# A change to a kernel

A Trainium2 kernel in Tile. Each change is traced through the code before it is run; then its result is given, and at the end why.

## The inputs

From the reference program:

~~~python
D_MODEL = 2048
BATCH = 1
SEQ = 256
DEPTH = 1
EPS = 1e-6
SSD_WIDTH = D_MODEL // 2
SSD_HEAD_DIM = 64
SSD_HEADS = SSD_WIDTH // SSD_HEAD_DIM
SSD_GROUPS = 2
SSD_STATE = 128
SSD_CONV = 4
SSD_CHUNK = 128
ATT_WIDTH = D_MODEL - SSD_WIDTH
ATT_HEAD_DIM = 128
ATT_HEADS = ATT_WIDTH // ATT_HEAD_DIM
ATT_KV_HEADS = 4
IDX_HEADS = 16
IDX_HEAD_DIM = 64
IDX_TOPK_MAX = 256
Q_BLOCK = 128
D_FF = 4 * D_MODEL
MIX_WIDTH = SSD_WIDTH + ATT_WIDTH
DT_COL_SCALE = 0.1
N_Z = SSD_WIDTH
N_BC = SSD_GROUPS * SSD_STATE
CONV_CH = SSD_WIDTH + 2 * N_BC
N_DT = SSD_HEADS
N_Q = ATT_HEADS * ATT_HEAD_DIM
N_KV = ATT_KV_HEADS * ATT_HEAD_DIM
N_QI = IDX_HEADS * IDX_HEAD_DIM
N_KI = IDX_HEAD_DIM
N_WI = IDX_HEADS
IN_SIZES = (N_Z, CONV_CH, N_DT, N_Q, N_KV, N_KV, N_QI, N_KI, N_WI)
IN_WIDTH = N_Z + CONV_CH + N_DT + N_Q + 2 * N_KV + N_QI + N_KI + N_WI
kernel_name = "hymba_ssd_dsa_hybrid"
_drawn_inputs = setup_inputs
def setup_inputs(seed: int = 0) -> dict:
    key = jax.random.key(seed)
    ks = jax.random.split(key, 20)
    f32 = jnp.float32
    nrm = lambda k, shape, s: jax.random.normal(k, shape, f32) * s
    gain = lambda k, shape: 1.0 + 0.02 * jax.random.normal(k, shape, f32)
    x = jax.random.normal(ks[0], (BATCH, SEQ, D_MODEL), f32)
    col_scale = jnp.ones((IN_WIDTH,), f32).at[N_Z + CONV_CH:N_Z + CONV_CH + N_DT].set(DT_COL_SCALE)
    w_in = nrm(ks[1], (DEPTH, D_MODEL, IN_WIDTH), D_MODEL ** -0.5) * col_scale
    conv_w = nrm(ks[2], (DEPTH, SSD_CONV, CONV_CH), SSD_CONV ** -0.5)
    conv_b = nrm(ks[3], (DEPTH, CONV_CH), 0.01)
    u = jax.random.uniform(ks[4], (DEPTH, SSD_HEADS), f32)
    dt0 = jnp.exp(u * (jnp.log(0.1) - jnp.log(0.001)) + jnp.log(0.001))
    dt_bias = dt0 + jnp.log(-jnp.expm1(-dt0))
    a_log = jnp.log(jax.random.uniform(ks[5], (DEPTH, SSD_HEADS), f32, 1.0, 16.0))
    d_skip = 1.0 + 0.1 * jax.random.normal(ks[6], (DEPTH, SSD_HEADS), f32)
    return {
        "x": x,
        "g_mix": gain(ks[7], (DEPTH, D_MODEL)),
        "w_in": w_in,
        "conv_w": conv_w,
        "conv_b": conv_b,
        "dt_bias": dt_bias,
        "a_log": a_log,
        "d_skip": d_skip,
        "g_ssd": gain(ks[8], (DEPTH, SSD_WIDTH)),
        "g_q": gain(ks[9], (DEPTH, ATT_HEAD_DIM)),
        "g_k": gain(ks[10], (DEPTH, ATT_HEAD_DIM)),
        "g_kidx": gain(ks[11], (DEPTH, IDX_HEAD_DIM)),
        "w_out": nrm(ks[12], (DEPTH, MIX_WIDTH, D_MODEL), MIX_WIDTH ** -0.5),
        "g_mlp": gain(ks[13], (DEPTH, D_MODEL)),
        "w_up": nrm(ks[14], (DEPTH, D_MODEL, D_FF), D_MODEL ** -0.5),
        "w_down": nrm(ks[15], (DEPTH, D_FF, D_MODEL), D_FF ** -0.5),
    }
def setup_inputs(seed=0):
    import zlib
    import numpy as np
    out = dict(_drawn_inputs(seed))
    spreads = {}
    factors = {'conv_b': 7.509, 'g_ssd': 4.752, 'g_q': 8.0, 'g_k': 8.0, 'g_kidx': 4.74, 'g_mlp': 3.415}
    for name, (base, spread) in spreads.items():
        noise = np.random.default_rng([zlib.crc32(name.encode()), seed]).standard_normal(out[name].shape)
        drawn = base * np.exp(spread * noise) if base else spread * noise
        out[name] = __import__('jax').numpy.asarray(drawn.astype(out[name].dtype))
    for name, factor in factors.items():
        out[name] = (out[name] * factor).astype(out[name].dtype)
    return out
~~~

## The kernel

This version passes the check below. Parts that the changes do not touch are left out, as marked.

~~~python
from contextlib import ExitStack
import numpy as np
import concourse.bass as bass
import concourse.tile as tile
from concourse import mybir
from concourse._compat import with_exitstack
F32 = mybir.dt.float32
F32R = mybir.dt.float32r
I32 = mybir.dt.int32
AF = mybir.ActivationFunctionType
OP = mybir.AluOpType
AX = mybir.AxisListType
P = 128
D = 2048
T = 256
NB = T // P
KT = D // P
DFF = 8192
EPS = 1e-6
NEG = -3.0e38
TAKEN = -3.4e38
MASKED = -1.0e30
TOPK = 64
HP = 600
WARM = 9
WB = 5
RB = 4
SPARE = 64
SHIFT = 16
SHIFT_W = 32
RUN = 4
STEP = 16
CUTS = {(0, 0): 320, (2, 1): 144, (4, 0): 160, (6, 1): 160, (8, 0): 160}
FIRST_W = 32
Z0, XBC0, DT0, Q0, K0, V0, QI0, KI0, WI0, END = (
    0, 1024, 2560, 2576, 3600, 4112, 4624, 5648, 5712, 5728)
M0W = 304
IN_BLOCKS = [
    ("k", [(K0, V0)]),
    ("m0", [(KI0, END), (DT0, Q0), (V0, V0 + 208)]),
    ("qi", [(QI0, KI0)]),
# ... lines 42 to 48 left out
PAIRED = ("qi", "xbc")
VC = {}
# ... lines 51 to 54 left out
NVC = _at
VR = {}
# ... lines 57 to 60 left out
NVR = _at
@with_exitstack
def hymba_kernel(ctx: ExitStack, tc: tile.TileContext, xn, xt, w_in, w_out, w_up, w_down, vcol, vrow, out):
    nc = tc.nc
    ctx.enter_context(tc.manual_schedule(engines={nc.tensor.engine}))
    keep = ctx.enter_context(tc.tile_pool(name="keep", bufs=1))
    wts = ctx.enter_context(tc.tile_pool(name="wts", bufs=1))
    small = ctx.enter_context(tc.tile_pool(name="small", bufs=2))
    ps = ctx.enter_context(tc.tile_pool(name="ps", bufs=4, space=bass.MemoryType.PSUM))
    mid_stack = ExitStack()
    mid = mid_stack.enter_context(tc.tile_pool(name="mid", bufs=1))
    u4 = dict(tag="u4", bufs=6)
    u2 = dict(tag="u2", bufs=6)
    Y = dict(k=20, q=8, cb=11, pv=3, gate0=10, gate1=7, res=3, rr=16, conv=9, sc=2, dec=3, y=3)
    tasks = []
    done = set()
    def advance(t):
        try:
            t[1] = next(t[0])
        except StopIteration:
            tasks.remove(t)
            done.add(t[2])
    def spawn(task, name):
        tasks.append([task, 0, name])
        advance(tasks[-1])
    def step():
        for t in list(tasks):
            if isinstance(t[1], int) and t[1] > 0:
                t[1] -= 1
            elif not isinstance(t[1], str) or t[1] in done:
                advance(t)
    def need(name):
        while name not in done:
            step()
    def vcp(name, i=0):
        return vc[:, VC[name] + i:VC[name] + i + 1]
    def operands(src, n, load=None, shift=0, parts=2):
        pitch = (n + 63) // 64 * 64
        with tc.high_priority(offset=HP):
            raw = wts.tile([P, parts, pitch], F32, name="raw", tag="raw", bufs=RB)
            both = wts.tile([P, 2 * parts * pitch + SPARE], F32R, name="w2", tag="w2", bufs=WB)
            hi, lo = (both[:, shift + i * parts * pitch:shift + (i + 1) * parts * pitch]
                      .rearrange("p (k c) -> p k c", k=parts)[:, :, :n] for i in range(2))
            src = src.rearrange("p (k c) -> p k c", k=parts)
            step = parts if load is None else 1
            for i in range(0, parts, step):
                s = slice(i, i + step)
                nc.sync.dma_start(raw[:, s, :n], src[:, s])
                if load is not None:
                    load()
                nc.scalar.copy(hi[:, s], raw[:, s, :n])
                nc.vector.tensor_tensor(lo[:, s], raw[:, s, :n], hi[:, s].bitcast(F32), op=OP.subtract)
        return hi, lo
    other = []
    def interrupted(kind):
        yes = any(o != kind for o in other)
        other.clear()
        return yes
    def mp(name):
        other.append(name)
        return ps.tile([P, 512], F32, name=name, tag="mid")
    def accumulator():
        return ps.tile([P, 512], F32, name="acc", tag="acc")
    def walk(a):
        return a.rearrange("p (c k i) -> p k c i", k=STEP // RUN, i=RUN)
    def product(src, n, left, load=None, tail=None, cuts={(0, 0): 320}):
        acc = [accumulator(), accumulator()]
        last = KT if tail is None else KT - 4
        if not interrupted("product") or n != 512:
            cuts = {}
        def part(kt, out, b, wh, wl, new=False):
            s = slice(b * P, (b + 1) * P)
            ah, al = left(kt)
            go = walk if out.shape[-1] == n else (lambda a: a)
            at = [0, cuts[kt, b], n] if (kt, b) in cuts else [0, out.shape[-1]]
            for i, j in zip(at, at[1:]):
                nc.tensor.matmul(go(out[:, i:j]), ah[:, s], go(wh[:, i:j]), start=(new or kt == 0) and i == 0, stop=False,
                                 skip_group_check=True)
            nc.tensor.matmul(go(out), al[:, s], go(wh), start=False, stop=False, skip_group_check=True)
            nc.tensor.matmul(go(out), ah[:, s], go(wl), start=False, stop=(kt == KT - 1), skip_group_check=True)
        kept = []
        for kt in range(KT):
            if kt % 2 == 0:
                hi, lo = operands(src[kt // 2], n, load, SHIFT)
            wh, wl = hi[:, kt % 2], lo[:, kt % 2]
            if kt < last:
                for b in range(NB):
                    part(kt, acc[b][:, :n], b, wh, wl)
            else:
                kept.append((kt, wh, wl))
            step()
        if tail is not None:
            for kt, wh, wl in kept:
                part(kt, acc[0], 0, wh, wl)
            tail(0, slice(0, n), acc[0], True)
            c = slice(0, n // 2)
            for kt, wh, wl in kept:
                part(kt, acc[1][:, c], 1, wh[:, c], wl[:, c])
            tail(1, c, acc[1][:, c], True)
            c = slice(n // 2, n)
            tail(1, c, acc[1][:, c], False)
            rest = mp("acc_t")[:, c]
            for i, (kt, wh, wl) in enumerate(kept):
                part(kt, rest, 1, wh[:, c], wl[:, c], i == 0)
            tail(1, c, rest, True)
        other.append("product")
        return acc
    def product_t(src, right):
        acc = accumulator().rearrange("p (c t) -> p c t", c=2)
        for i in range(4):
            hi, lo = operands(src[i], 1024, shift=SHIFT, parts=1)
            c = i % 2
            for k in range(8):
                kt = 8 * (i // 2) + k
                x = right(kt)
                s = slice(k * P, (k + 1) * P)
                todo = [(hi, 0, 0, T), (lo, 0, 0, T), (hi, 0, T, T)]
                if interrupted("narrow"):
                    todo[:1] = [(hi, 0, 0, P), (hi, P, P, T - P)]
                for j, (w, at, fr, n) in enumerate(todo):
                    nc.tensor.matmul(acc[:, c, at:at + n], w[:, 0, s], x[:, fr:fr + n], start=(i + k + j == 0),
                                     stop=(i >= 2 and k == 7 and j == len(todo) - 1), skip_group_check=True)
                if k % 4 == 3:
                    step()
        other.append("narrow")
        return acc
    def product_w(src, right):
        acc = [accumulator(), accumulator()]
        for i in range(4):
            hi, lo = operands(src[i], 1024, shift=SHIFT_W, parts=1)
            out = acc[i % 2]
            for k in range(8):
                x = right(8 * (i // 2) + k)
                s = slice(k * P, (k + 1) * P)
                todo = [(hi, 0, 2 * T), (lo, 0, T)]
                if interrupted("wide"):
                    todo[:1] = [(hi, 0, FIRST_W), (hi, FIRST_W, 2 * T - FIRST_W)]
                for j, (w, at, n) in enumerate(todo):
                    nc.tensor.matmul(walk(out[:, at:at + n]), w[:, 0, s], walk(x[:, at:at + n]),
                                     start=(i < 2 and k + j == 0), stop=(i >= 2 and k == 7 and j == len(todo) - 1),
                                     skip_group_check=True)
                if k % 4 == 3:
                    step()
        other.append("wide")
        return acc
    ones = keep.tile([P, P], F32, name="ones")
    nc.gpsimd.memset(ones, 1.0)
    warm = small.tile([P, 1], F32, name="warm")
    nc.scalar.activation(warm, ones[:, :1], AF.Exp)
    pt = ps.tile([P, 512], F32, name="ps_w", tag="mid")
    for i in range(WARM):
        nc.tensor.matmul(pt[:, :P], ones, ones, start=True, stop=True)
    vc = keep.tile([P, NVC], F32, name="vc")
    keep.tile([P, 48], F32, name="gap0")
    hx = keep.tile([P, KT, 2 * T], F32R, name="hx")
    keep.tile([P, 16], F32, name="gap1")
    room = keep.tile([P, 4096], F32, name="room", tag="xr")
    x_done = []
    n_done = []
    ss1 = keep.tile([P, NB, 4], F32, name="ss1")
    def load_x():
        kt = len(x_done)
        if kt % 2 == 0:
            x_done.append(mid.tile([P, 2, T], F32, name="xT", **u4))
            nc.sync.dma_start(x_done[-1], xt[:, kt:kt + 2, :])
        else:
            x_done.append(x_done[-1])
        xT = x_done[-1][:, kt % 2, :]
        if kt == 0:
            nc.scalar.dma_start(vc, vcol)
        nc.scalar.activation(hx[:, kt, :T], xT, AF.Copy, scale=vcp("g_mix", kt))
        nc.vector.scalar_tensor_tensor(hx[:, kt, T:], xT, vcp("g_mix", kt), hx[:, kt, :T].bitcast(F32),
                                       op0=OP.mult, op1=OP.subtract)
    def load_n():
        n_done.append(None)
        if len(n_done) % 2 == 0 and len(n_done) <= 8:
            j = len(n_done) // 2 - 1
            t = mid.tile([P, NB, 512], F32, name="xrow", **u4)
            nc.sync.dma_start(t, xn[:, :, 512 * j:512 * j + 512])
            for b in range(NB):
                nc.scalar.activation(t[:, b, :], t[:, b, :], AF.Square, accum_out=ss1[:, b, j:j + 1])
    def h_left(kt):
        return hx[:, kt, :T], hx[:, kt, T:]
    in_off = {}
    off = 0
    for name, cols in IN_BLOCKS:
        n = sum(b - a for a, b in cols)
        in_off[name] = (off, n)
        off += n * D
    def in_block(name, load=None):
        o, n = in_off[name]
        src = w_in[o:o + n * D].rearrange("(g p c) -> g p c", g=8, p=P)
        return product(src, n, h_left, load)
    def in_pair(name, i):
        o = in_off[name][0] + i * 256 * D
        return product_t(w_in[o:o + 256 * D].rearrange("(h p c) -> h p c", h=4, p=P), lambda kt: hx[:, kt, :])
    first_of_all = tc.high_priority()
    first_of_all.__enter__()
    jp = keep.tile([P, P], I32, name="jp")
    nc.gpsimd.iota(jp, pattern=[[1, P]], base=0, channel_multiplier=-1)
    ident = keep.tile([P, P], F32, name="ident")
    nc.vector.tensor_scalar(ident, jp, 0.0, None, op0=OP.is_equal)
    le = keep.tile([P, P], F32, name="le")
    nc.vector.tensor_scalar(le, jp, 0.0, None, op0=OP.is_ge)
    gt = keep.tile([P, P], F32, name="gt")
    nc.vector.tensor_scalar(gt, jp, 0.0, None, op0=OP.is_lt)
    gtr = keep.tile([P, P], F32R, name="gtr")
    nc.vector.tensor_copy(gtr, gt)
    neg = keep.tile([P, T], F32, name="neg")
# ... lines 270 to 272 left out
    def rsqrt(dst, src, scale, name, v=nc.vector):
        shape = list(src.shape)
        h = small.tile(shape, F32, name=f"rx_{name}", tag="rx")
        v.tensor_scalar(h, src, 0.5 * scale, 0.5 * EPS, op0=OP.mult, op1=OP.add)
        y = small.tile(shape, I32, name=f"ry_{name}", tag="ry")
        v.tensor_scalar(y, h.bitcast(I32), -0.5, float(0x5F3759DF - (1 << 22) - (1 << 31)), op0=OP.mult, op1=OP.add)
        yf = y.bitcast(F32)
        t = small.tile(shape, F32, name=f"rt_{name}", tag="rt")
        for it in range(3):
            v.tensor_tensor(t, yf, yf, op=OP.mult)
            v.tensor_tensor(t, t, h, op=OP.mult)
            v.tensor_scalar(t, t, 1.5, None, op0=OP.subtract)
            v.tensor_tensor(dst if it == 2 else yf, t, yf, op=OP.mult)
    rstd = keep.tile([P, NB], F32, name="rstd")
    rrow = mid.tile([P, T], F32, name="rrow")
    vr = keep.tile([P, 48], F32, name="vr")
    def stats():
        nc.sync.dma_start(vr, vrow)
        sst1 = small.tile([P, NB], F32, name="sst1", tag="sst1")
        nc.vector.tensor_reduce(out=sst1, in_=ss1, axis=AX.X, op=OP.add)
        rsqrt(rstd, sst1, 1.0 / D, "x", nc.vector)
        done.add("rstd")
        dg = mid.tile([P, NB, P], F32, name="dg", **u2)
        for b in range(NB):
            nc.vector.tensor_scalar(dg[:, b, :], ident, rstd[:, b:b + 1], None, op0=OP.mult)
        yield Y["rr"]
        pt = mp("ps_r")
        for b in range(NB):
            nc.tensor.matmul(pt[:, b * P:(b + 1) * P], ones, dg[:, b, :], start=True, stop=True)
        nc.scalar.copy(rrow, pt[:, :T])
    def evac(dst, src, b):
        nc.scalar.activation(dst, src, AF.Copy, scale=rstd[:, b:b + 1])
    xdt = room[:, :2048].rearrange("p (c x) -> p c x", c=NB)
    v = room[:, 2048:3072].rearrange("p (c x) -> p c x", c=NB)
    kT = room[:, 3072:].rearrange("p (h k) -> p h k", h=4)
    def transposes(src, n, name):
        pt = mp(f"pt_{name}")
        for i in range(n):
            nc.tensor.transpose(pt[:, i * P:(i + 1) * P], src[:, i * P:(i + 1) * P], ident)
        return pt
    def head_norm(acc, dst, gain, name):
        if name[0] != "k":
            yield "rstd"
        s4 = small.tile([P, NB, 4], F32, name="s4", tag="s4")
        r4 = small.tile([P, NB, 4], F32, name="r4", tag="r4")
        src = []
        for b in range(NB):
            t = mid.tile([P, 512], F32, name="qn", **u2)
            src.append(t)
            if name[0] == "k":
                nc.scalar.copy(t, acc[b])
            else:
                evac(t, acc[b], b)
            sq = mid.tile([P, 512], F32, name="sq", **u2)
            nc.scalar.activation(sq, t, AF.Square)
            nc.vector.tensor_reduce(out=s4[:, b, :], in_=sq.rearrange("p (h d) -> p h d", h=4), axis=AX.X, op=OP.add)
        if name[0] == "k":
            yield "rstd"
# ... lines 331 to 335 left out
        for b in range(NB):
            s3 = src[b].rearrange("p (h d) -> p h d", h=4)
            nc.vector.tensor_tensor(s3, s3, r4[:, b, :, None].to_broadcast([P, 4, P]), op=OP.mult)
        yield Y[name[0]]
        for b in range(NB):
            p = transposes(src[b], 4, name)
            nc.scalar.activation(dst[b], p.rearrange("p (h t) -> p h t", h=4), AF.Copy, scale=gain)
            yield 0
    sm = [mid.tile([P, 96], F32, name=f"sm{b}") for b in range(NB)]
    kss = keep.tile([P, NB], F32, name="kss")
    krs = keep.tile([P, NB], F32, name="krs")
    kih = mid.tile([P, T], F32R, name="kih")
    kil = mid.tile([P, 2, T], F32R, name="kil")
    qis = []
    wis = mid.tile([P, NB, 16], F32, name="wis")
    def index_keys():
        for b in range(NB):
            j = small.tile([P, 64], F32, name="kj", tag="kj")
# ... lines 354 to 356 left out
        for b in range(NB):
            kd.append(mid.tile([P, 2, 64], F32, name=f"kd{b}", **u2))
# ... lines 359 to 371 left out
    def index_queries(acc):
        st = mid.tile([P, 4, T], F32R, name="qis", **u4)
        qis.append(st)
        s4 = st.rearrange("p (c r) t -> p c r t", r=2)
        for i in range(2):
            s, o = slice(64 * i, 64 * i + 64), slice(64 - 64 * i, 128 - 64 * i)
            nc.scalar.copy(s4[s, :, i, :], acc[s])
            nc.vector.tensor_tensor(s4[o, :, i, :], acc[s], s4[s, :, i, :].bitcast(F32), op=OP.subtract)
    def row(n, w=16):
        return vr[:, VR[n]:VR[n] + w]
    dt = mid.tile([P, NB, 16], F32, name="dt")
    adt = mid.tile([P, NB, 16], F32, name="adt")
    adh = mid.tile([P, NB, 16], F32R, name="adh")
    adl = mid.tile([P, NB, 16], F32R, name="adl")
    dst_ = mid.tile([P, 16], F32, name="dstate")
    eac = mid.tile([P, 16], F32, name="eac")
    def rates():
        ea = mid.tile([P, 16], F32, name="ea")
        nc.scalar.activation(ea, row("a_log"), AF.Exp)
        e = mid.tile([P, NB, 16], F32, name="sp_e")
        for b in range(NB):
            nc.vector.tensor_tensor(dt[:, b, :], sm[b][:, 80:96], row("dt_bias"), op=OP.add)
        na = mid.tile([P, NB, 16], F32, name="sp_a")
        nc.vector.scalar_tensor_tensor(na, dt, -1.0, dt, op0=OP.mult, op1=OP.max)
        nc.scalar.activation(e, na, AF.Exp, scale=-1.0)
        s = mid.tile([P, NB, 16], F32, name="sp_s")
# ... lines 398 to 400 left out
        u = mid.tile([P, NB, 16], F32, name="sp_u")
        nc.vector.tensor_tensor(u, s, s, op=OP.mult)
        pl = mid.tile([P, NB, 16], F32, name="sp_p")
# ... lines 404 to 419 left out
    amask = mid.tile([P, NB, T], F32, name="amask")
    def choose(b):
        nk = (b + 1) * P
        sc = mid.tile([P, T], F32, name=f"sc{b}", tag="sc", bufs=2)
        first = True
        for g in range(4):
# ... lines 426 to 430 left out
            for r in range(2):
                rl = mid.tile([P, 2, T], F32, name="rl", **u2)
# ... lines 433 to 441 left out
        for it in range(TOPK // 8):
            m8 = small.tile([P, 8], F32, name="m8", tag="m8")
# ... lines 444 to 448 left out
    def index():
        yield "index_keys"
        yield 5
        yield from choose(0)
        yield from choose(1)
    xs = mid.tile([P, NB, 1024], F32, name="xs")
    bc = mid.tile([P, 4, T], F32, name="bc")
    hd = lambda t: t.rearrange("p (h d) -> p h d", d=64)
    def conv(acc, i):
        pad = mid.tile([P, 2, T + 3], F32, name="pad", tag="pad", bufs=2)
        nc.gpsimd.memset(pad[:, :, :3], 0.0)
        nc.vector.tensor_tensor(pad[:, :, 3:], acc, rrow[:, None, :].to_broadcast([P, 2, T]), op=OP.mult)
        o = mid.tile([P, 2, T], F32, name="xc", **u2) if i < 4 else bc[:, 2 * (i - 4):2 * (i - 4) + 2, :]
# ... lines 462 to 479 left out
    bn = mid.tile([P, T], F32, name="bn")
    cbm = mid.tile([P, NB, 2, P], F32, name="cbm")
    def inputs():
        yield "conv3"
        xdd[0] = mid.tile([P, 1024], F32, name="xdd", **u4)
        nc.vector.tensor_tensor(hd(xdd[0]), hd(xdt[:, 0, :]), dst_[:, :, None].to_broadcast([P, 16, 64]), op=OP.mult)
    def states():
# ... lines 487 to 501 left out
        state = mid.tile([P, 1024], F32, name="state", **u4)
# ... lines 503 to 508 left out
    def ssd(c, g):
        m = []
        for q in range(2):
            h0 = 8 * g + 4 * q
            vvs = []
            for a in (adh, adl):
                vvs.append(mid.tile([P, 4, P], F32R, name="vv", tag="vv", bufs=4))
# ... lines 516 to 521 left out
            mt = mid.tile([P, 4, P], F32, name="mt", **u2)
# ... lines 523 to 531 left out
        half = xs[:, c, 512 * g:512 * g + 512]
        nc.vector.tensor_tensor(half, half, pt, op=OP.add)
        if c == 1:
            pt = mp("ps_yo")
            nc.tensor.matmul(pt, bc[:, 2 + g, P:], xdd[1][:, 512 * g:512 * g + 512], start=True, stop=True)
            t = mid.tile([P, 512], F32, name="yo", **u2)
# ... lines 538 to 540 left out
    def ssd_all():
        yield "states"
        yield 2
        for g in range(2):
            for c in range(NB):
                yield from ssd(c, g)
            done.add(f"ssd{g}")
    yah = mid.tile([P, 8, T], F32R, name="yah")
    yal = mid.tile([P, 8, T], F32R, name="yal")
    def split(hi, lo, k0, b, pt):
        p3 = pt.rearrange("p (k t) -> p k t", k=4)
        s = slice(b * P, (b + 1) * P)
        nc.scalar.copy(hi[:, k0:k0 + 4, s], p3)
        nc.vector.tensor_tensor(lo[:, k0:k0 + 4, s], p3, hi[:, k0:k0 + 4, s].bitcast(F32), op=OP.subtract)
    def attend(hp, b, qT):
        nk = (b + 1) * P
        L = mid.tile([P, 4, T], F32, name=f"L{b}", **u4)
        mx = small.tile([P, 4], F32, name="mx", tag="mx")
        sm4 = small.tile([P, 4], F32, name="sm4", tag="sm4")
        for r in range(2):
            pt = mp(f"ps_l{b}").rearrange("p (r k) -> p r k", r=2)
            for i in range(2):
                nc.tensor.matmul(pt[:, i, :nk], qT[:, 2 * r + i, :], kT[:, 2 * hp + r, :nk], start=True, stop=True)
            nc.vector.scalar_tensor_tensor(L[:, 2 * r:2 * r + 2, :nk], pt[:, :, :nk], float(P) ** -0.5,
                                           amask[:, b, None, :nk].to_broadcast([P, 2, nk]),
                                           op0=OP.mult, op1=OP.add)
        nc.vector.tensor_reduce(out=mx, in_=L[:, :, :nk], axis=AX.X, op=OP.max)
        nc.vector.tensor_scalar(mx, mx, -1.0, None, op0=OP.mult)
        for h in range(4):
# ... lines 570 to 575 left out
        for kb in range(b + 1):
            t = mid.tile([P, 512], F32, name=f"pT{b}{kb}", **u2)
            pt = mp(f"ps_pt{b}")
            for i in range(4):
                nc.tensor.transpose(pt[:, i * P:(i + 1) * P], L[:, i, kb * P:(kb + 1) * P], ident)
            nc.scalar.copy(t, pt)
            pT.append(t)
        yield Y["pv"]
        pt = mp(f"ps_o{b}")
        for r in range(2):
            hk = 2 * hp + r
            for kb in range(b + 1):
                nc.tensor.matmul(pt[:, r * T:(r + 1) * T], v[:, kb, hk * P:(hk + 1) * P],
                                 pT[kb][:, r * T:(r + 1) * T], start=(kb == 0), stop=(kb == b))
        split(yah, yal, 4 * hp, b, pt)
    def attention(hp, acc):
        q = [mid.tile([P, 4, P], F32, name=f"qT{hp}{b}", tag="qT", bufs=3) for b in range(NB)]
        yield from head_norm(acc, q, vcp("g_q"), f"q{hp}")
        yield "k"
        yield "index"
        yield 2
        for b in (1, 0):
            spawn(attend(hp, b, q[b]), f"att{hp}{b}")
            yield 3
    def split_rows(rows, hi, lo, k0, gain):
        for k in range(0, 4, 2):
            pt = mp("ps_sr").rearrange("p (k t) -> p k t", k=2)
            for i in range(2):
                for b in range(NB):
                    nc.tensor.transpose(pt[:, i, b * P:(b + 1) * P], rows[b][:, (k + i) * P:(k + i + 1) * P], ident)
            for i in range(2):
                kt = k0 + k + i
                nc.scalar.activation(hi[:, kt, :], pt[:, i, :], AF.Copy, scale=gain(kt))
                nc.vector.scalar_tensor_tensor(lo[:, kt, :], pt[:, i, :], gain(kt), hi[:, kt, :].bitcast(F32),
                                               op0=OP.mult, op1=OP.subtract)
            yield 0
    ys = {}
    def gate(g, acc):
        s2 = small.tile([P, NB], F32, name="s2", tag="s2")
        r2 = small.tile([P, NB], F32, name="r2", tag="r2")
        zs = []
        for b in range(NB):
            zs.append(mid.tile([P, 512], F32, name="zs", **u2))
# ... lines 619 to 621 left out
        for b in range(NB):
            nc.vector.tensor_tensor(rows[b], rows[b], zs[b], op=OP.mult)
            j = mid.tile([P, 512], F32, name="zj", **u2)
            nc.scalar.activation(j, rows[b], AF.Square, accum_out=s2[:, b:b + 1])
        rsqrt(r2, s2, 1.0 / 512, f"z{g}", nc.vector)
        hi = mid.tile([P, 4, T], F32R, name="ysh", **u4)
        lo = mid.tile([P, 4, T], F32R, name="ysl", **u4)
        ys[g] = hi, lo
        for b in range(NB):
            nc.scalar.activation(rows[b], rows[b], AF.Copy, scale=r2[:, b:b + 1])
        yield Y[f"gate{g}"]
        yield from split_rows(rows, hi, lo, 0, lambda kt: vcp("g_ssd", 4 * g + kt))
    xr = []
    x2x = []
    def run():
        acc = in_block("k", load_x)
        spawn(head_norm(acc, [kT[:, :, b * P:(b + 1) * P] for b in range(NB)], vcp("g_k"), "k"), "k")
        acc = in_block("m0", load_n)
# ... lines 640 to 654 left out
        acc = in_block("m1")
# ... lines 656 to 666 left out
        xr = keep.tile([P, NB, D], F32, name="xr", tag="xr")
        for j in range(4):
            nc.sync.dma_start(xr[:, :, 512 * j:512 * j + 512], xn[:, :, 512 * j:512 * j + 512])
        def y_left(kt):
            if kt < 8:
                return yah[:, kt, :], yal[:, kt, :]
            need(f"gate{kt // 4 - 2}")
            hi, lo = ys[kt // 4 - 2]
            return hi[:, kt % 4, :], lo[:, kt % 4, :]
        ss2 = keep.tile([P, NB, 4], F32, name="ss2")
        box = []
        def residual(j, acc):
            rows = [xr[:, b, 512 * j:512 * j + 512] for b in range(NB)]
            for b in range(NB):
                nc.vector.tensor_tensor(rows[b], rows[b], acc[b], op=OP.add)
            yield Y["res"] if j < 3 else 1
            if not box:
                box.append(keep.tile([P, KT, 2 * T], F32R, name="x2x", tag="hx"))
            yield from split_rows(rows, box[0][:, :, :T], box[0][:, :, T:], 4 * j, lambda kt: vcp("g_mlp", kt))
            for b in range(NB):
                junk = mid.tile([P, 512], F32, name="junk2", **u2)
                nc.scalar.activation(junk, rows[b], AF.Square, accum_out=ss2[:, b, j:j + 1])
        for j in range(4):
            spawn(residual(j, product(w_out[j], 512, y_left)), f"res{j}")
        return xr, box, ss2
    xr, box, ss2 = run()
    def x2(kt):
        if kt >= KT - 4:
            need("res3")
        return box[0][:, kt, :]
    first = product_w(w_up[0], x2)
    while tasks:
        step()
    sst = keep.tile([P, NB], F32, name="sst")
    rs2 = keep.tile([P, NB], F32, name="rs2")
    rs4 = keep.tile([P, NB], F32, name="rs4")
    nc.vector.tensor_reduce(out=sst, in_=ss2, axis=AX.X, op=OP.add)
    rsqrt(rs2, sst, 1.0 / D, "x2")
    nc.vector.tensor_tensor(rs4, rs2, rs2, op=OP.mult)
    mid_stack.close()
    mlp = ctx.enter_context(tc.tile_pool(name="mlp", bufs=2))
    def up(q):
        uh = mlp.tile([P, KT, T], F32R, name="uh")
        ul = mlp.tile([P, KT, T], F32R, name="ul")
        for j in range(8):
            r = mlp.tile([P, 2, T], F32, name="r")
            for c, acc in enumerate(first if q + j == 0 else product_w(w_up[8 * q + j], x2)):
                nc.scalar.copy(r[:, c], acc[:, T:])
                nc.vector.tensor_tensor(r[:, c], r[:, c], acc[:, :T], op=OP.add)
            nc.vector.scalar_tensor_tensor(r, r, 0.0, r, op0=OP.max, op1=OP.mult)
            s = slice(2 * j, 2 * j + 2)
            nc.scalar.copy(uh[:, s, :], r)
            nc.vector.tensor_tensor(ul[:, s, :], r, uh[:, s, :].bitcast(F32), op=OP.subtract)
        return uh, ul
    def down(q, u):
        for j in range(4):
            def add(b, c, acc, store):
                c = slice(512 * j + c.start, 512 * j + c.stop)
                nc.vector.scalar_tensor_tensor(xr[:, b, c], acc, rs4[:, b:b + 1], xr[:, b, c], op0=OP.mult, op1=OP.add)
                if q == 3 and store:
                    nc.sync.dma_start(out[b * P:(b + 1) * P, c], xr[:, b, c])
            end = q == 3 and j == 3
            acc = product(w_down[4 * q + j], 512, lambda kt: (u[0][:, kt, :], u[1][:, kt, :]), tail=add if end else None,
                          cuts=CUTS)
            for b in range(0 if end else NB):
                add(b, slice(0, 512), acc[b], True)
    u = [up(0)]
    for q in range(1, 4):
        u.append(up(q))
        down(q - 1, u[q - 1])
    down(3, u[3])
def _tiles(w, n):
    m = w.shape[1] // n
    return np.ascontiguousarray(w.reshape(8, 2, P, m, n).transpose(3, 0, 2, 1, 4)).reshape(m, 8, P, 2 * n)
def _pairs(w):
    m = w.shape[1] // 256
    return np.ascontiguousarray(w.reshape(2, 8, P, m, 2, P).transpose(3, 0, 4, 2, 1, 5)).reshape(m, 4, P, 1024)
def kernel(x, g_mix, w_in, conv_w, conv_b, dt_bias, a_log, d_skip, g_ssd, g_q, g_k, g_kidx, w_out, g_mlp,
           w_up, w_down):
    import concourse.bacc as bacc
    from concourse.bass_utils import run_bass_kernel_spmd as run
    a = {k: np.asarray(v) for k, v in locals().items() if k in _NAMES}
    x2 = a["x"].reshape(T, D)
    wi = a["w_in"][0]
    wo = a["w_out"][0]
    order = np.r_[1024:2048, 0:1024]
    wd = a["w_down"][0]
    arrays = {
        "xn": np.ascontiguousarray(x2.reshape(NB, P, D).transpose(1, 0, 2)),
        "xt": np.ascontiguousarray(x2.T.reshape(KT, P, T).transpose(1, 0, 2)),
        "w_in": np.concatenate([
            (_pairs(wi[:, cols[0][0]:cols[0][1]]) if name in PAIRED else
             _tiles(np.concatenate([wi[:, s:e] for s, e in cols], axis=1), sum(e - s for s, e in cols))).ravel()
            for name, cols in IN_BLOCKS]),
        "w_out": _tiles(wo[order], 512),
        "w_up": _pairs(a["w_up"][0]),
        "w_down": np.concatenate([_tiles(wd[q * D:(q + 1) * D], 512) for q in range(4)]),
        "vcol": np.ascontiguousarray(np.concatenate([
            a["g_mix"][0].reshape(16, P), a["conv_w"][0].reshape(48, P), a["conv_b"][0].reshape(12, P),
            a["g_ssd"][0].reshape(8, P), a["g_mlp"][0].reshape(16, P), a["g_q"], a["g_k"], np.concatenate([a["g_kidx"], a["g_kidx"]], axis=1)]).T),
        "vrow": np.ascontiguousarray(np.broadcast_to(np.concatenate([
            a["dt_bias"][0], a["a_log"][0], a["d_skip"][0]]), (P, NVR))),
    }
    nc = bacc.Bacc("TRN2", target_bir_lowering=False, num_devices=1)
    args = {k: nc.dram_tensor(f"in_{k}", v.shape, F32, kind="ExternalInput").ap() for k, v in arrays.items()}
    out = nc.dram_tensor("out_y", (T, D), F32, kind="ExternalOutput").ap()
    with tile.TileContext(nc) as tc:
        hymba_kernel(tc, out=out, **args)
    r = run(nc, [{f"in_{k}": v for k, v in arrays.items()}], core_ids=[0])
    return r.results[0]["out_y"].reshape(1, T, D)
_NAMES = ("x", "g_mix", "w_in", "conv_w", "conv_b", "dt_bias", "a_log", "d_skip", "g_ssd", "g_q", "g_k", "g_kidx",
          "w_out", "g_mlp", "w_up", "w_down")
~~~

## The check

Each version is built for the chip and then run in the instruction-level simulator with its race detector on. The run must end, and the outputs must be finite and agree with the reference within bounds. A version can fail by a data race, a semaphore race, a deadlock, NaN or inf, wrong values, a read of memory that it has not written, or a refusal by the build. The simulator fills memory that was never written with NaN and refuses most reads of bytes that still belong to an earlier tile. Tile gives a tile its slot at its first write; tiles of one tag take their slots in the order in which the code first writes them, while other ready work may be reordered; a deadlock over slots is found when the kernel is built.

## Change 1, to the kernel above

~~~diff
--- before.py
+++ after.py
@@ -30,8 +30,12 @@
 SHIFT_W = 32
 RUN = 4
 STEP = 16
-CUTS = {(0, 0): 320, (2, 1): 144, (4, 0): 160, (6, 1): 160, (8, 0): 160}
+CUTS = {0: 320, 5: 144, 8: 160, 13: 160, 16: 160}
 FIRST_W = 32
+PARTS = (0, 11, 22, 32)
+SEVEN = {2, 4, 6}
+A11, A21, A12, A22 = range(4)
+S3, S1, S2, S4 = 1, 4, 5, 6
 Z0, XBC0, DT0, Q0, K0, V0, QI0, KI0, WI0, END = (
     0, 1024, 2560, 2576, 3600, 4112, 4624, 5648, 5712, 5728)
 M0W = 304
@@ -119,52 +123,33 @@
     def mp(name):
         other.append(name)
         return ps.tile([P, 512], F32, name=name, tag="mid")
-    def accumulator():
-        return ps.tile([P, 512], F32, name="acc", tag="acc")
+    def accumulator(tag="acc"):
+        return ps.tile([P, 512], F32, name="acc", tag=tag)
     def walk(a):
         return a.rearrange("p (c k i) -> p k c i", k=STEP // RUN, i=RUN)
-    def product(src, n, left, load=None, tail=None, cuts={(0, 0): 320}):
+    def product(src, n, left, load=None):
         acc = [accumulator(), accumulator()]
-        last = KT if tail is None else KT - 4
-        if not interrupted("product") or n != 512:
-            cuts = {}
-        def part(kt, out, b, wh, wl, new=False):
-            s = slice(b * P, (b + 1) * P)
-            ah, al = left(kt)
-            go = walk if out.shape[-1] == n else (lambda a: a)
-            at = [0, cuts[kt, b], n] if (kt, b) in cuts else [0, out.shape[-1]]
-            for i, j in zip(at, at[1:]):
-                nc.tensor.matmul(go(out[:, i:j]), ah[:, s], go(wh[:, i:j]), start=(new or kt == 0) and i == 0, stop=False,
-                                 skip_group_check=True)
-            nc.tensor.matmul(go(out), al[:, s], go(wh), start=False, stop=False, skip_group_check=True)
-            nc.tensor.matmul(go(out), ah[:, s], go(wl), start=False, stop=(kt == KT - 1), skip_group_check=True)
-        kept = []
+        cut = interrupted("product") and n == 512
         for kt in range(KT):
             if kt % 2 == 0:
                 hi, lo = operands(src[kt // 2], n, load, SHIFT)
             wh, wl = hi[:, kt % 2], lo[:, kt % 2]
-            if kt < last:
-                for b in range(NB):
-                    part(kt, acc[b][:, :n], b, wh, wl)
-            else:
-                kept.append((kt, wh, wl))
+            ah, al = left(kt)
+            for b in range(NB):
+                s = slice(b * P, (b + 1) * P)
+                three(acc[b][:, :n], ah[:, s], al[:, s], wh, wl, kt == 0, kt == KT - 1,
+                      320 if cut and kt == b == 0 else None)
             step()
-        if tail is not None:
-            for kt, wh, wl in kept:
-                part(kt, acc[0], 0, wh, wl)
-            tail(0, slice(0, n), acc[0], True)
-            c = slice(0, n // 2)
-            for kt, wh, wl in kept:
-                part(kt, acc[1][:, c], 1, wh[:, c], wl[:, c])
-            tail(1, c, acc[1][:, c], True)
-            c = slice(n // 2, n)
-            tail(1, c, acc[1][:, c], False)
-            rest = mp("acc_t")[:, c]
-            for i, (kt, wh, wl) in enumerate(kept):
-                part(kt, rest, 1, wh[:, c], wl[:, c], i == 0)
-            tail(1, c, rest, True)
         other.append("product")
         return acc
+    def three(out, ah, al, wh, wl, first, last, cut=None):
+        go = walk if out.shape[-1] != 256 else (lambda a: a)
+        at = [0, cut, out.shape[-1]] if cut else [0, out.shape[-1]]
+        for i, j in zip(at, at[1:]):
+            nc.tensor.matmul(go(out[:, i:j]), ah, go(wh[:, i:j]), start=first and i == 0, stop=False,
+                             skip_group_check=True)
+        nc.tensor.matmul(go(out), al, go(wh), start=False, stop=False, skip_group_check=True)
+        nc.tensor.matmul(go(out), ah, go(wl), start=False, stop=last, skip_group_check=True)
     def product_t(src, right):
         acc = accumulator().rearrange("p (c t) -> p c t", c=2)
         for i in range(4):
@@ -184,8 +169,8 @@
                     step()
         other.append("narrow")
         return acc
-    def product_w(src, right):
-        acc = [accumulator(), accumulator()]
+    def product_w(src, right, tag="acc"):
+        acc = [accumulator(tag), accumulator(tag)]
         for i in range(4):
             hi, lo = operands(src[i], 1024, shift=SHIFT_W, parts=1)
             out = acc[i % 2]
@@ -705,39 +690,141 @@
     nc.vector.tensor_tensor(rs4, rs2, rs2, op=OP.mult)
     mid_stack.close()
     mlp = ctx.enter_context(tc.tile_pool(name="mlp", bufs=2))
-    def up(q):
-        uh = mlp.tile([P, KT, T], F32R, name="uh")
-        ul = mlp.tile([P, KT, T], F32R, name="ul")
-        for j in range(8):
-            r = mlp.tile([P, 2, T], F32, name="r")
-            for c, acc in enumerate(first if q + j == 0 else product_w(w_up[8 * q + j], x2)):
+    def up(h, tag):
+        u = []
+        for j in range(PARTS[h + 1] - PARTS[h]):
+            n = 7 if j in SEVEN else 4
+            full = mlp.tile([P, 7, P], F32, name="r")
+            r = full[:, :4].rearrange("p (c b) t -> p c (b t)", c=2)
+            for c, acc in enumerate(first if h + j == 0 else product_w(w_up[PARTS[h] + j], x2, tag)):
                 nc.scalar.copy(r[:, c], acc[:, T:])
                 nc.vector.tensor_tensor(r[:, c], r[:, c], acc[:, :T], op=OP.add)
             nc.vector.scalar_tensor_tensor(r, r, 0.0, r, op0=OP.max, op1=OP.mult)
-            s = slice(2 * j, 2 * j + 2)
-            nc.scalar.copy(uh[:, s, :], r)
-            nc.vector.tensor_tensor(ul[:, s, :], r, uh[:, s, :].bitcast(F32), op=OP.subtract)
-        return uh, ul
-    def down(q, u):
-        for j in range(4):
-            def add(b, c, acc, store):
-                c = slice(512 * j + c.start, 512 * j + c.stop)
-                nc.vector.scalar_tensor_tensor(xr[:, b, c], acc, rs4[:, b:b + 1], xr[:, b, c], op0=OP.mult, op1=OP.add)
-                if q == 3 and store:
+            if n == 7:
+                for o, x, y, op in ((S1, A21, A22, OP.add), (S2, S1, A11, OP.subtract), (S3, A11, A21, OP.subtract),
+                                    (S4, A12, S2, OP.subtract)):
+                    nc.vector.tensor_tensor(full[:, o], full[:, x], full[:, y], op=op)
+            shape = [P, 7 if j in SEVEN else 4, P]
+            uh = mlp.tile(shape, F32R, name="uh", tag=f"uh{j}", bufs=1)
+            ul = mlp.tile(shape, F32R, name="ul", tag=f"ul{j}", bufs=1)
+            nc.scalar.copy(uh[:, :n], full[:, :n])
+            nc.vector.tensor_tensor(ul[:, :n], full[:, :n], uh[:, :n].bitcast(F32), op=OP.subtract)
+            u.append((uh, ul))
+        return u
+    def weights(j, g, seven):
+        if not seven:
+            ops = [operands(w_down[2 * j + c, g], 512, shift=SHIFT) for c in range(2)]
+            return [[(ops[c][0][:, k], ops[c][1][:, k]) for c in range(2)] for k in range(2)]
+        with tc.high_priority(offset=HP):
+            raws = []
+            for c in range(2):
+                raws.append(wts.tile([P, 2, 512], F32, name="raw", tag="raw", bufs=RB))
+                nc.sync.dma_start(raws[c], w_down[2 * j + c, g].rearrange("p (k c) -> p k c", k=2))
+            both = mlp.tile([P, 2 * 3 * 512 + SPARE], F32R, name="wt")
+            th, tl = (both[:, SHIFT + i * 1536:SHIFT + (i + 1) * 1536].rearrange("p (k c) -> p k c", k=3) for i in range(2))
+            t = mlp.tile([P, 3, 512], F32, name="t", bufs=1)
+            nc.gpsimd.tensor_tensor(t[:, 0], raws[1][:, 1], raws[1][:, 0], op=OP.subtract)
+            nc.gpsimd.tensor_tensor(raws[1][:, 0], raws[1][:, 0], raws[0][:, 0], op=OP.subtract)
+            nc.gpsimd.tensor_tensor(t[:, 1], raws[1][:, 1], raws[1][:, 0], op=OP.subtract)
+            nc.gpsimd.tensor_tensor(t[:, 2], raws[0][:, 1], t[:, 1], op=OP.subtract)
+            ops = []
+            for raw in raws:
+                w2 = wts.tile([P, 2 * 2 * 512 + SPARE], F32R, name="w2", tag="w2", bufs=WB)
+                hi, lo = (w2[:, SHIFT + i * 1024:SHIFT + (i + 1) * 1024].rearrange("p (k c) -> p k c", k=2) for i in range(2))
+                nc.scalar.copy(hi, raw)
+                nc.vector.tensor_tensor(lo, raw, hi.bitcast(F32), op=OP.subtract)
+                ops.append((hi, lo))
+            nc.scalar.copy(th, t)
+            nc.vector.tensor_tensor(tl, t, th.bitcast(F32), op=OP.subtract)
+        pick = lambda o, k: (o[0][:, k], o[1][:, k])
+        (b11, b21), (t1, b22) = ([pick(o, k) for k in range(2)] for o in ops)
+        t3, t2, t4 = (pick((th, tl), k) for k in range(3))
+        return b11, b21, b22, t1, t2, t3, t4
+    def down(h, u, tags):
+        pairs = len(u)
+        marked = SEVEN
+        for j in range(2):
+            end = h == 2 and j == 1
+            outs = [accumulator(tags[j]) for _ in range(4)]
+            acc = [outs[:2], outs[2:]]
+            cut = CUTS if interrupted("down") else {}
+            count = [0]
+            def go(out, left, slot, w, first, last=False):
+                three(out, left[0][:, slot], left[1][:, slot], *w, first, last, cut.get(count[0]))
+                count[0] += 1
+            def add(b, c, src, store=False):
+                c = slice(1024 * j + c.start, 1024 * j + c.stop)
+                nc.vector.scalar_tensor_tensor(xr[:, b, c], src, rs4[:, b:b + 1], xr[:, b, c], op0=OP.mult, op1=OP.add)
+                if store:
                     nc.sync.dma_start(out[b * P:(b + 1) * P, c], xr[:, b, c])
-            end = q == 3 and j == 3
-            acc = product(w_down[4 * q + j], 512, lambda kt: (u[0][:, kt, :], u[1][:, kt, :]), tail=add if end else None,
-                          cuts=CUTS)
-            for b in range(0 if end else NB):
-                add(b, slice(0, 512), acc[b], True)
-    u = [up(0)]
-    for q in range(1, 4):
-        u.append(up(q))
-        down(q - 1, u[q - 1])
-    down(3, u[3])
+            half = [slice(0, 512), slice(512, 1024)]
+            ps7 = None
+            kept = []
+            for g in range(pairs):
+                seven = g in marked
+                w = weights(j, PARTS[h] + g, seven)
+                if seven:
+                    b11, b21, b22, t1, t2, t3, t4 = w
+                    new = ps7 is None
+                    if new:
+                        ps7 = [accumulator(tags[1 - j]) for _ in range(4)]
+                    p1, p5, p6, p7 = ps7
+                    done = g == max(marked)
+                    go(p1, u[g], A11, b11, new, done)
+                    go(acc[0][0], u[g], A12, b21, False)
+                    go(acc[0][1], u[g], S4, b22, False)
+                    go(p5, u[g], S1, t1, new, done)
+                    go(p7, u[g], S3, t3, new, done)
+                    go(p6, u[g], S2, t2, new, done)
+                    go(acc[1][0], u[g], A22, t4, False)
+                    if done:
+                        s1 = mlp.tile([P, 512], F32, name="s1", bufs=1)
+                        nc.scalar.copy(s1, p1)
+                        add(0, half[0], p1)
+                        nc.vector.tensor_tensor(s1, s1, p6, op=OP.add)
+                        s2 = mlp.tile([P, 512], F32, name="s2", bufs=1)
+                        nc.vector.tensor_tensor(s2, s1, p7, op=OP.add)
+                        add(1, half[0], s2)
+                        nc.vector.tensor_tensor(s1, s1, p5, op=OP.add)
+                        add(0, half[1], s1)
+                        nc.vector.tensor_tensor(s2, s2, p5, op=OP.add)
+                        add(1, half[1], s2)
+                elif end and g >= pairs - 2:
+                    kept.append((u[g], w))
+                else:
+                    for k in range(2):
+                        for c in range(2):
+                            for b in range(NB):
+                                go(acc[b][c], u[g], 2 * k + b, w[k][c], g + k == 0, g == pairs - 1 and k == 1)
+            if not end:
+                for c in range(2):
+                    for b in range(NB):
+                        add(b, half[c], acc[b][c], h == 2)
+                other.append("down")
+                continue
+            for b, c in ((0, 0), (1, 0), (0, 1)):
+                for left, w in kept:
+                    for k in range(2):
+                        go(acc[b][c], left, 2 * k + b, w[k][c], False, left is u[-1] and k == 1)
+                add(b, half[c], acc[b][c], True)
+            c = slice(0, 256)
+            for left, w in kept:
+                for k in range(2):
+                    go(acc[1][1][:, c], left, 2 * k + 1, [x[:, c] for x in w[k][1]], False, left is u[-1] and k == 1)
+            add(1, slice(512, 768), acc[1][1][:, c], True)
+            c = slice(256, 512)
+            add(1, slice(768, 1024), acc[1][1][:, c])
+            rest = accumulator(tags[0])[:, c]
+            for i, (left, w) in enumerate(kept):
+                for k in range(2):
+                    go(rest, left, 2 * k + 1, [x[:, c] for x in w[k][1]], i + k == 0, left is u[-1] and k == 1)
+            add(1, slice(768, 1024), rest, True)
+    for h, (tag, tags) in enumerate((("acc", ("mid", "acc")), ("mid", ("acc", "mid")), ("acc", ("mid", "acc")))):
+        down(h, up(h, tag), tags)
 def _tiles(w, n):
     m = w.shape[1] // n
-    return np.ascontiguousarray(w.reshape(8, 2, P, m, n).transpose(3, 0, 2, 1, 4)).reshape(m, 8, P, 2 * n)
+    g = w.shape[0] // 256
+    return np.ascontiguousarray(w.reshape(g, 2, P, m, n).transpose(3, 0, 2, 1, 4)).reshape(m, g, P, 2 * n)
 def _pairs(w):
     m = w.shape[1] // 256
     return np.ascontiguousarray(w.reshape(2, 8, P, m, 2, P).transpose(3, 0, 4, 2, 1, 5)).reshape(m, 4, P, 1024)
@@ -760,7 +847,7 @@
             for name, cols in IN_BLOCKS]),
         "w_out": _tiles(wo[order], 512),
         "w_up": _pairs(a["w_up"][0]),
-        "w_down": np.concatenate([_tiles(wd[q * D:(q + 1) * D], 512) for q in range(4)]),
+        "w_down": _tiles(wd, 512),
         "vcol": np.ascontiguousarray(np.concatenate([
             a["g_mix"][0].reshape(16, P), a["conv_w"][0].reshape(48, P), a["conv_b"][0].reshape(12, P),
             a["g_ssd"][0].reshape(8, P), a["g_mlp"][0].reshape(16, P), a["g_q"], a["g_k"], np.concatenate([a["g_kidx"], a["g_kidx"]], axis=1)]).T),
~~~

### Trace

1. The diff, hunk by hunk.
- Constants: `CUTS` is keyed by a running count; `PARTS`, `SEVEN` and slot names are new.
- `accumulator(tag)`; `product` loses its tail and cut table; `three` holds the three matmuls; `product_w` takes a tag.
- `up(h, tag)`: `r` grows to [P,7,P]; per-pair tiles `uh{j}`, `ul{j}`, bufs=1.
- `weights`: new `wt`, `t`, GpSimd subtractions, two `raw` and two `w2` tiles per special pair.
- `down`: four `outs`, four `ps7` banks, `s1`, `s2`, new stores.
- `_tiles` takes g from the row count; `w_down` becomes one 4-D array.

2. `product` and `three`. Is the old result kept? `cut` applies only to kt=0, b=0, n=512, at 320, as the old default did. `start=first and i == 0` clears the bank on the first piece; the second piece has start False and overwrites where bits are clear, as the Trainium skill's PSUM page states. Were a block 256 wide, `walk` would merely be skipped, which changes column order of streaming on both sides alike. Cut pieces 144, 160, 320 and their rests 368, 352, 192 divide by 16. `three` is defined after `product` but before `run()` calls it. No fault.

3. Weight layout. `w.reshape(32, 2, P, 4, 512).transpose(3, 0, 2, 1, 4)` gives [4,32,128,1024]. `w_down[2 * j + c, PARTS[h] + g]` reaches at most [3,31], and holds rows 256·pair+128k+p, columns 512(2j+c) on. `w_out` and `w_in` have 2048 rows, so g=8 as before.

4. Activation layout. For pair j, `r[:, c]` is d_ff sub-block c over 256 tokens. The view "p (c b) t -> p c (b t)" puts it at slots 2c+b, contiguous. So slot 0 is A11, 1 is A21 (token block 1, k=0), 2 is A12, 3 is A22, agreeing with `2 * k + b`. The lengths 11, 11, 10 cover pairs 0..31; `first` is used only at h=j=0.

5. Does `S3 = 1` destroy A21 too early? Order: slot 4 = A21+A22; slot 5 = S1−A11; slot 1 = A11−A21, in place over the same elements; slot 6 = A12−S2. A21 has no later reader: the seven products use slots 0,2,6,4,1,5,3. The input and output patterns are identical, so the partial-overlap hazard does not arise.

6. Right side. `t[:,0]`=B22−B12=T3; `raws[1][:,0]` becomes B12−B11=T1; `t[:,1]`=B22−T1=T2; `t[:,2]`=B21−T2. The splits of `raws` come after, yielding (B11,B21) and (T1,B22). The returned tuple `b11, b21, b22, t1, t2, t3, t4` is unpacked in that order. GpSimd touches only SBUF fp32 there, and partitions do not cross cores.

7. Recombination, expanded. C11 = P1 + A12·B21: `add(0, half[0], p1)` plus acc[0][0]. C12 = P1+P6+P5+S4·B22: `s1` after p5, plus acc[0][1]. C21 = P1+P6+P7+A22(B21−T2): `s2` plus acc[1][0]. C22 = P1+P6+P7+P5: `s2` after p5. Checking C22: A11B11+S2T2+S3T3+S1T1. With S2=S1−A11 and T2=B22−T1: S2T2+S1T1 = S1B22−A11B22+A11T1. Adding A11B11 gives S1B22−A11B22+A11B12; adding (A11−A21)(B22−B12) leaves (S1−A21)B22+A21B12 = A22B22+A21B12. Correct. The sign in step 6's last term is the right one, since C21 subtracts A22(T2−B21).

8. Start flags. g=0 is ordinary, so all four `outs` start at k=0 through `g + k == 0`. ps7 starts at g=2 (`new`), accumulates at 4, stops at 6. Count 16 is p1 at g=2 (8 calls each for g=0,1): its cut starts only the first piece. Each accumulator is a full bank, so no start clears another group's bits.

9. End, h=2, j=1, pairs=10. g=8,9 go to `kept`; all ps7 adds precede them. Three whole outputs finish and store; acc[1][1][:,0:256] finishes and stores; the other half adds its partial sum without storing; `rest` starts fresh at `i + k == 0`, adds and stores. All columns 512..1023 of b=1 are stored once after their last add. `out` inside `add` is the kernel's argument, as only `go` has its own parameter of that name. The j=0, h=2 stores come through `h == 2`.

10. PSUM slots: four each of `acc` and `mid`, eight banks. h=0: up on acc; j=0 outs mid, ps7 acc; j=1 outs acc, ps7 mid. j=1 outs wait for the ps7 reads at g=6 of j=0, earlier in the TensorE order. j=1 ps7 waits for j=0's final adds, whose matmuls are also earlier. up(1) on mid follows ps7's release at g=6. h=1 mirrors this; h=2 repeats h=0. `rest` on mid takes a released ps7 slot. No cycle.

11. SBUF slots. `kept` holds four `w2` of five; no further `w2` is asked for afterwards. A special pair holds two `w2` and one of two `wt`. `t` bufs=1 frees after `th`, `tl`. up(1)'s `uh0` waits for down(0)'s last read, wholly earlier on TensorE. Does `high_priority` invert this? Tag order is code order, and each wait points at earlier work.

12. Space. mlp: r 2·3584=7168; u tiles 2·(8·2048+3·3584)=54272; wt 2·12544=25088; t 6144; s1, s2 4096: total 96768. Old mlp was 69632, but the closed `mid` pool held the same region. Visible `mid`: u4 24576, u2 12288, rrow 1024, sm 768, kih+kil 3072, wis 128, dt/adt/adh/adl 512, dst_+eac 128, ea+sp_* 704, amask 2048, sc 2048, xs 8192, bc 4096, pad 4160, bn+cbm 3072, vv 8192, yah+yal 16384, qT 6144: 97536. Unseen tiles only add. So the mlp peak lies 768 bytes below a peak that already fits; `keep`, `wts` and `small` do not grow there.

13. PSUM reads. `tensor_tensor(s1, s1, p6)` and the `add` calls take one PSUM tensor each. `nc.scalar.copy(s1, p1)` and `add(0, half[0], p1)` read one bank from two engines with no data dependency. Could they collide? Tile's bank tracking serializes any same-bank pair of two engines within a tensor.

14. Operands: stationary [128,128] F32R slices, moving F32R slices written by ScalarE copy or VectorE subtract, as for `w2`. Every slot read in `uh[:, :n]` is written: 7 for 2,4,6, else 4, matching `marked`.

15. Values. Sums are formed in fp32 before the hi/lo split, so the extra error is a few fp32 roundings over 9 of 32 pairs, with some cancellation. The exact bound is not shown; no selection happens after this point.

16. Weighing. The bodies left out (part of `run` and others) do not call the changed functions except `product`, `product_w` and `accumulator` with defaults. Nothing found fails. The riskiest new access is the pair of p1 reads, closed by per-bank serialization; next is space, closed by the 97536 of `mid`. The forecast is that it passes, with numeric tolerance and slot scheduling as the remaining doubt.

Verdict before the run: it passes the check (chance of passing: 86 in 100).

### Result

The version passed the check. It also gave the right result on a Trainium2 chip.

## Why change 1 passed

A near version produced NaN or inf:

~~~text
output 0 (1, 256, 2048): relative error nan (under 2e-2 is asked for); farthest at (0, 0, 0): nan for 5.970187664031982; 262144 of 524288 elements are not finite
~~~

From that version to this one:

~~~diff
--- before.py
+++ after.py
@@ -800,5 +800,5 @@
                 for c in range(2):
                     for b in range(NB):
-                        add(b, half[c], acc[b][c])
+                        add(b, half[c], acc[b][c], h == 2)
                 other.append("down")
                 continue
~~~

The easiest place to break is the split of the output store. `down` stores through `add(..., store)`, which defaults to `store=False`, and `end` is true only for `h == 2 and j == 1`. The other column half, `h == 2, j == 0`, takes the `if not end` path, where only the fourth argument of `add(b, half[c], acc[b][c], h == 2)` issues `nc.sync.dma_start(out[...])`.

The near version lacks that argument, so no DMA writes columns 0 to 1023 of `out`. That is 2 blocks × 128 rows × 1024 columns = 262144 elements, exactly the message's count out of 524288, starting at (0, 0, 0). The rule comes from the check and the message: memory never written is filled with NaN, so output columns that no DMA writes come out as NaN. `xr` itself was computed; it just never left SBUF.

The passing order is also right. Each of these stores follows the last add to its slice, because the `ps7` adds run at g=6, before the final loop. The remaining half is stored by the tail code.

The trace in hindsight. Step 9 decided it: "The j=0, h=2 stores come through `h == 2`" is the line the near version lacks. A false aside, in step 9: "only `go` has its own parameter of that name"; `three` also takes `out`, and `product_w` has a local `out`, but neither shadows it inside `add`. Step 16's claim that left-out bodies call the changed functions only with defaults rests on unseen lines. Step 13 is also loose in saying that the `add` calls take one PSUM tensor each: the three that are given `s1` or `s2` read SBUF alone, which does no harm. The recounts in steps 7, 8 and 12 hold. The pass settles tolerance, slots and space; the correct chip run shows no harm from the two reads of `p1`.

To carry over. When a rewritten output loop gives its store flag a default of False and splits off a special last iteration, list every output column range and name the call that stores it, after its last add.
